# A change to a kernel

A Trainium2 kernel in Tile. Each change is traced through the code before it is run; then its result is given, and at the end why.

## The inputs

From the reference program:

~~~python
D_MODEL = 1024
BATCH = 1
SEQ = 1024
DEPTH = 2
GRID_W = 64
CTX_LEN = 256
N_EVEN = (DEPTH + 1) // 2
N_ODD = DEPTH // 2
DEEPNORM_ALPHA = (2 * DEPTH) ** 0.25
DEEPNORM_BETA = (8 * DEPTH) ** -0.25
LN_EPS = 1e-6
RMS_EPS = 1e-6
LRU_WIDTH = D_MODEL
LRU_HEADS = 16
LRU_HEAD_DIM = LRU_WIDTH // LRU_HEADS
CONV_W = 4
LRU_C = 8.0
FNET_GROUPS = 4
FNET_WIDTH = D_MODEL // 2
FNET_GROUP_DIM = FNET_WIDTH // FNET_GROUPS
MIX0_WIDTH = LRU_WIDTH + FNET_WIDTH
IN0_WIDTH = 2 * MIX0_WIDTH
MLA_HEADS = 16
Q_LORA = 256
KV_LORA = 128
QK_NOPE = 64
QK_ROPE = 32
V_DIM = 64
QK_DIM = QK_NOPE + QK_ROPE
MLA_WIDTH = MLA_HEADS * V_DIM
IN1_WIDTH = Q_LORA + KV_LORA + QK_ROPE + MLA_WIDTH
ROPE_PAIRS = QK_ROPE // 4
ROPE_THETA = 10000.0
ATTN_SCALE = QK_DIM ** -0.5
Q_BLOCK = 128
kernel_name = 'hybrid_rglru_fnet_mla_dit'
_drawn_inputs = setup_inputs
def setup_inputs(seed: int = 0) -> dict:
    key = jax.random.key(seed)
    keys = iter(jax.random.split(key, 40))
    def normal(shape, scale):
        return jax.random.normal(next(keys), shape, jnp.float32) * scale
    D = D_MODEL
    a0 = jax.random.uniform(next(keys), (N_EVEN, 2, LRU_WIDTH), jnp.float32, 0.9, 0.999)
    s = a0 ** (1.0 / LRU_C)
    lru_lambda = jnp.log(s) - jnp.log1p(-s)
    return {
        'x': normal((BATCH, SEQ, D), 1.0),
        'c': normal((BATCH, D), 1.0),
        'ctx': normal((BATCH, CTX_LEN, D), 1.0),
        'c_ctx': normal((D,), 1.0),
        'ada_w': normal((DEPTH, D, 3 * D), D ** -0.5),
        'ada_b': normal((DEPTH, 3 * D), 0.02),
        'ln_g': 1.0 + normal((DEPTH, D), 0.02),
        'ln_b': normal((DEPTH, D), 0.02),
        'w_in_rf': normal((N_EVEN, D, IN0_WIDTH), D ** -0.5),
        'conv_w': normal((N_EVEN, CONV_W, LRU_WIDTH), CONV_W ** -0.5),
        'conv_b': normal((N_EVEN, LRU_WIDTH), 0.02),
        'lru_gate_w': normal((N_EVEN, 2, 2, LRU_HEADS, LRU_HEAD_DIM, LRU_HEAD_DIM), LRU_HEAD_DIM ** -0.5),
        'lru_gate_b': normal((N_EVEN, 2, 2, LRU_WIDTH), 0.02),
        'lru_lambda': lru_lambda,
        'fnet_w': normal((N_EVEN, FNET_GROUPS, FNET_GROUP_DIM, FNET_GROUP_DIM), FNET_GROUP_DIM ** -0.5),
        'fnet_b': normal((N_EVEN, FNET_WIDTH), 0.02),
        'w_out_rf': normal((N_EVEN, MIX0_WIDTH, D), MIX0_WIDTH ** -0.5 * DEEPNORM_BETA),
        'w_in_mla': normal((N_ODD, D, IN1_WIDTH), D ** -0.5),
        'q_norm_g': 1.0 + normal((N_ODD, Q_LORA), 0.02),
        'kv_norm_g': 1.0 + normal((N_ODD, KV_LORA), 0.02),
        'w_uq': normal((N_ODD, Q_LORA, MLA_HEADS * QK_DIM), Q_LORA ** -0.5),
        'w_ukv': normal((N_ODD, KV_LORA, MLA_HEADS * (QK_NOPE + V_DIM)), KV_LORA ** -0.5),
        'w_out_mla': normal((N_ODD, MLA_WIDTH, D), MLA_WIDTH ** -0.5 * DEEPNORM_BETA),
    }
def setup_inputs(seed=0):
    import zlib
    import numpy as np
    out = dict(_drawn_inputs(seed))
    spreads = {}
    factors = {'lru_gate_b': 8.0, 'fnet_b': 8.0, 'q_norm_g': 8.0, 'kv_norm_g': 8.0}
    for name, (base, spread) in spreads.items():
        noise = np.random.default_rng([zlib.crc32(name.encode()), seed]).standard_normal(out[name].shape)
        drawn = base * np.exp(spread * noise) if base else spread * noise
        out[name] = jnp.asarray(drawn.astype(out[name].dtype))
    for name, factor in factors.items():
        out[name] = (out[name] * factor).astype(out[name].dtype)
    return out
~~~

## The kernel

This version passes the check below. Parts that the changes do not touch are left out, as marked.

~~~python
from contextlib import ExitStack
import numpy as np
import concourse.bass as bass
import concourse.tile as tile
from concourse import mybir
F32 = mybir.dt.float32
F32R = mybir.dt.float32r
AF = mybir.ActivationFunctionType
ALU = mybir.AluOpType
AX = mybir.AxisListType
PSUM = bass.MemoryType.PSUM
DRAM = bass.MemoryType.DRAM
P = 128
D = 1024
NC = 256
NL = 1024
T = NC + NL
KT = D // P
NT = T // P
H = 16
ALPHA = 4.0 ** 0.25
SCALE = 96.0 ** -0.5
LN_EPS = 1e-6
RMS_EPS = 1e-6
PB = 6
WA = 6
# ... lines 27 to 33 stand in the diff
GRP = {0: [(2, 4)], 1: [(0, 2, (0, 1, 2))], 2: [(0, 2, (3, 4, 5))], 3: [(0, 2, (6, 7)), (6, 4, (0,))], 4: [(6, 4, (1, 2, 3))], 5: [(6, 4, (4, 5, 6, 7))]}
WG = 6
WT = 3
W2 = 1
LAG = 2
UB = 3
AH = {0: (), 2: (0, 1, 2), 6: ()}
GL = {0: (0, 2, 4, 6), 2: (1, 3, 5, 7), 6: (1, 3, 5, 7)}
NW1 = 4
CH3 = ((0, 512), (512, 512), (1024, 256))
def _body(ctx, tc, ap, out, dbg=None):
    nc = tc.nc
    V, S, G, TE = nc.vector, nc.scalar, nc.gpsimd, nc.tensor
    dbg = dbg or {}
    def load(o, i):
        nc.sync.dma_start(out=o, in_=i)
    def f(x):
        return x.bitcast(F32)
    def pool(name, bufs=1, space=None, side=None):
        st = ExitStack()
# ... lines 54 to 56 left out
        p = st.enter_context(tc.tile_pool(name=name, bufs=bufs, reuse_waits="tile", **kw))
        return p, st.close
    def copy(eng, o, i):
        if eng is S:
            S.copy(out=o, in_=i)
        else:
            eng.tensor_copy(out=o, in_=i)
    def split(hi, lo, src, eh, el):
        copy(eh, hi, src)
        el.tensor_tensor(out=lo, in0=src, in1=f(hi), op=ALU.subtract)
    def mm3(o, lh, ll, rh, rl, start, stop):
        TE.matmul(o, lh, rh, start=start, stop=False)
        TE.matmul(o, lh, rl, start=False, stop=False)
        TE.matmul(o, ll, rh, start=False, stop=stop)
    const, const_c = pool("const")
    dram = ctx.enter_context(tc.tile_pool(name="dram", bufs=1, space=DRAM))
# ... lines 73 to 81 left out
    def vv(n, i=0, w=1):
        return vec[:, off[n] + i : off[n] + i + w]
    lam = vv("lam", 0, 16)
    vpos = const.tile([P, 16], F32, name="vpos")
    vneg = const.tile([P, 16], F32, name="vneg")
# ... lines 87 to 90 left out
    V.tensor_scalar(out=t0, in0=lam, scalar1=-1.0, scalar2=None, op0=ALU.mult)
    V.tensor_tensor(out=t1, in0=lam, in1=t0, op=ALU.min)
    S.activation(out=t1, in_=t1, func=AF.Exp)
    V.tensor_scalar(out=t2, in0=t1, scalar1=2.0, scalar2=None, op0=ALU.add)
    V.reciprocal(out=t2, in_=t2)
    V.tensor_tensor(out=t1, in0=t1, in1=t2, op=ALU.mult)
    V.tensor_tensor(out=t2, in0=t1, in1=t1, op=ALU.mult)
    NS = 8
    V.tensor_scalar(out=vneg, in0=t2, scalar1=2.0 / (2 * NS + 1), scalar2=2.0 / (2 * NS - 1), op0=ALU.mult, op1=ALU.add)
    for k in range(NS - 2, -1, -1):
        V.tensor_tensor(out=vneg, in0=vneg, in1=t2, op=ALU.mult)
        V.tensor_scalar(out=vneg, in0=vneg, scalar1=2.0 / (2 * k + 1), scalar2=None, op0=ALU.add)
    V.tensor_tensor(out=vneg, in0=vneg, in1=t1, op=ALU.mult)
    V.tensor_scalar(out=t0, in0=t0, scalar1=0.0, scalar2=None, op0=ALU.max)
    V.tensor_tensor(out=vpos, in0=vneg, in1=t0, op=ALU.add)
    V.tensor_scalar(out=vneg, in0=vpos, scalar1=-8.0, scalar2=None, op0=ALU.mult)
    V.tensor_scalar(out=vpos, in0=vpos, scalar1=8.0, scalar2=None, op0=ALU.mult)
# ... lines 108 to 112 left out
    def gtile(nm):
        return g_ps.tile([P, 512], F32, tag="g", name=nm)
    cond = const.tile([P, KT, 32], F32, name="cond")
    V.memset(cond, 0.0)
    cnd = const.tile([P, KT, 2], F32, name="cnd")
    load(cnd, ap["cond"])
    sgc = const.tile([P, KT, 2], F32, name="sgc")
    S.activation(out=sgc, in_=cnd, func=AF.Sigmoid)
    V.tensor_tensor(out=cond[:, :, 0:2], in0=cnd, in1=sgc, op=ALU.mult)
    mod = const.tile([P, 2, 2, 16], F32, name="mod")
    gate_dr = dram.tile([2, 2, D], F32, name="gate_dr")
    ut_p, ut_c = pool("ut", side="left")
    uh = [ut_p.tile([P, T], F32R, name=f"uh{k}") for k in range(KT)]
    ul = [ut_p.tile([P, T], F32R, name=f"ul{k}") for k in range(KT)]
    w_p, w_c = pool("w0", 2, side="left")
    ada_p, ada_c = pool("ada", side="right")
    def ada_mm(acc, w, kt, start, stop):
        for j in range(4):
            TE.matmul(acc[32 * j : 32 * j + 32, :], cond[:, kt, :], w[:, 512 * j : 512 * j + 512],
                      start=start, stop=stop, tile_position=(0, 32 * j))
# ... lines 133 to 148 stand in the diff
        for b in range(4):
            TE.transpose(tr[:, b, :], row[:, P * b : P * b + P], ident)
        bias = vv(f"adab{l}", 0, 16).rearrange("p (j b) -> p j b", b=4)
        for m in range(2):
            V.tensor_tensor(out=mod[:, l, m, :].rearrange("p (j b) -> p j b", b=4),
                            in0=tr.rearrange("p b (j r) -> p j b r", r=32)[:, :, :, m],
                            in1=bias, op=ALU.add)
        V.tensor_scalar(out=mod[:, l, :, 8:16], in0=mod[:, l, :, 8:16], scalar1=1.0, scalar2=None, op0=ALU.add)
    def ada_gate(row):
        gb = ada_p.tile([P, 512], F32, name="adagb")
        load(gb, ap["adab_g"])
        V.tensor_tensor(out=row, in0=row, in1=gb, op=ALU.add)
        for l in range(2):
            for hf in range(2):
                j = 2 * l + hf
# ... lines 164 to 169 stand in the diff
            w = a0_p.tile([P, 512], F32, tag="adaw", name=f"adaw0{h}{kt}")
            load(w, ap["ada_0"][h, kt])
            for j in range(4):
                mm = TE.matmul(acc[32 * j : 32 * j + 32, 0:P], cond[:, kt, :], w[:, P * j : P * j + P],
                               start=(kt == 0), stop=(kt == KT - 1), tile_position=(0, 32 * j))
            ada_end[h, kt] = mm.ins
        row = a0_p.tile([P, P], F32, tag="row", bufs=2, name=f"adarow0{h}")
        V.tensor_copy(out=row, in_=acc[:, 0:P])
        tr = gtile(f"adatr0{h}")
        TE.transpose(tr[:, 0:P], row, ident)
        bias = vv("adab0", 0, 16).rearrange("p (s h i) -> p s h i", s=2, i=2)
        for m in range(2):
            V.tensor_tensor(out=mod[:, 0, m, :].rearrange("p (s h i) -> p s h i", s=2, i=2)[:, :, h, :],
                            in0=tr[:, 0:P].rearrange("p (s i r) -> p s i r", s=2, r=32)[:, :, :, m],
                            in1=bias[:, :, h, :], op=ALU.add)
        V.tensor_scalar(out=mod[:, 0, :, 8 + 2 * h : 10 + 2 * h], in0=mod[:, 0, :, 8 + 2 * h : 10 + 2 * h],
                        scalar1=1.0, scalar2=None, op0=ALU.add)
    xt_p, xt_c = pool("xt", 3, side="right")
    def u0(kt):
        x = xt_p.tile([P, T], F32, tag="xt", name=f"xt{kt}")
        load(x, ap["x_cm"][:, kt, :])
        cuts = (0, NC, 512, T) if kt in CUT else (0, NC, T)
        for a, b in zip(cuts, cuts[1:]):
            m = 1 if b == NC else 0
            V.tensor_scalar(out=x[:, a:b], in0=x[:, a:b], scalar1=mod[:, 0, m, 8 + kt : 9 + kt],
                            scalar2=mod[:, 0, m, kt : kt + 1], op0=ALU.mult, op1=ALU.add)
        cuts = (0, 512, T) if kt in CUT else (0, T)
        for a, b in zip(cuts, cuts[1:]):
# ... lines 198 to 228 stand in the diff
        if c[0] == "a":
            ada_part(i)
        elif c[0] == "w":
            ws[12 - 12 * i] = w0_load(12 - 12 * i, S)
        else:
            u0(i)
    xt_c()
    a0_c()
    aw_p, aw_c = pool("adaw", 1, side="right")
    lru = None
    def silu_gate(m, p, work=()):
        z = in0(12 + m, work)
        sg = p.tile([P, T], F32, tag="sg", bufs=2 if p is lru else 1, name=f"sg{m}")
        S.activation(out=sg, in_=z[:, :T], func=AF.Sigmoid)
        V.tensor_tensor(out=sg, in0=sg, in1=z[:, :T], op=ALU.mult)
        return sg
# ... lines 245 to 340 stand in the diff
    fo_p, fo_c = pool("fo", side="left")
    ft_p, ft_c = pool("ft", side="right")
    fus = [ft_p.tile([P, T], F32, name=f"fu{i}") for i in range(2)]
    evs = ft_p.tile([P, 640], F32, name="ev")
    ods = ft_p.tile([P, 640], F32, name="od")
    fold = ft_p.tile([P, 4, 256], F32, name="fold")
    fw = ft_p.tile([P, 512], F32, name="fw")
    S.dma_start(out=fw, in_=ap["fw"])
    dft = [ft_p.tile([P, P], F32, name=n) for n in ("cosd", "sind")]
    for d, n in zip(dft, ("cosd", "sind")):
        S.dma_start(out=d, in_=ap[n])
    tabs = {}
    for n in ("cos_h", "cos_l", "sin_h", "sin_l"):
        t = ft_p.tile([P, 2, 2, 256], F32R, name=n)
        G.dma_start(out=t, in_=ap[n])
        tabs[n] = t
    tc_c = ft_p.tile([P, P], F32, name="cos_c")
    load(tc_c, ap["cos_c"])
    tc_s = ft_p.tile([P, P], F32, name="sin_c")
    load(tc_s, ap["sin_c"])
    alt = ft_p.tile([P, 256 + P], F32, name="alt")
# ... lines 362 to 368 stand in the diff
                TE.matmul(ps, d, fw, start=True, stop=True)
                S.copy(out=o, in_=ps)
        u, ev, od = fus[g % 2], evs, ods
        S.copy(out=u, in_=z[:, :T])
        cg, sgm = cw[:, P * g : P * g + P], sw[:, P * g : P * g + P]
        for s, b, n in ((0, 0, NC), (NC, NCH, NL)):
            fw_ = u[:, s + 1 : s + n // 2]
            bw_ = u[:, s + n - 1 : s + n // 2 : -1]
            V.tensor_tensor(out=ev[:, b + 1 : b + n // 2], in0=fw_, in1=bw_, op=ALU.add)
            V.tensor_tensor(out=od[:, b + 1 : b + n // 2], in0=fw_, in1=bw_, op=ALU.subtract)
        V.tensor_copy(out=ev[:, 0:1], in_=u[:, 0:1])
        V.memset(od[:, 0:1], 0.0)
        for i, (src, op) in enumerate(((ev, ALU.add), (ev, ALU.subtract), (od, ALU.subtract), (od, ALU.add))):
            V.tensor_tensor(out=fold[:, i, 1:256], in0=src[:, NCH + 1 : NCH + 256],
                            in1=src[:, NCH + 511 : NCH + 256 : -1], op=op)
        V.tensor_tensor(out=fold[:, 0, 0:1], in0=u[:, NC : NC + 1], in1=u[:, NC + NLH : NC + NLH + 1], op=ALU.add)
        V.tensor_tensor(out=fold[:, 1, 0:1], in0=u[:, NC : NC + 1], in1=u[:, NC + NLH : NC + NLH + 1], op=ALU.subtract)
        V.memset(fold[:, 2:4, 0:1], 0.0)
        mid = ft_p.tile([P, 4], F32, tag="mid", name=f"mid{g}")
        V.tensor_copy(out=mid[:, 0:1], in_=u[:, NCH : NCH + 1])
        V.tensor_copy(out=mid[:, 2:3], in_=ev[:, NCH + 256 : NCH + 257])
        for q, (s, n) in enumerate(((0, NC), (NC, NL))):
# ... lines 391 to 393 left out
            V.tensor_tensor(out=mid[:, 2 * q + 1 : 2 * q + 2], in0=pr[:, 0:1], in1=pr[:, 1:2], op=ALU.subtract)
        fo = fo_p.tile([P, T], F32, tag=f"fo{g}", name=f"fo{g}")
# ... lines 396 to 399 left out
        hl = {}
        def channel(n, f0, wt):
            def run():
                aps = gtile(f"aps{g}{n}")
                for i in range(4):
                    TE.matmul(aps[:, P * i : P * i + P], fold[:, f0 + i // 2, P * (i % 2) : P * (i % 2) + P], wt, start=True, stop=True)
                hi = ft_p.tile([P, 512], F32R, tag=f"{n}h", name=f"{n}h{g}")
                lo = ft_p.tile([P, 512], F32R, tag=f"{n}l", name=f"{n}l{g}")
                split(hi, lo, aps, S, V)
                hl[n] = (hi, lo)
            return run
        def small():
            cps = gtile(f"cps{g}")
            TE.matmul(cps[:, 0:P], ev[:, 0:NCH], cg, start=True, stop=True)
            TE.matmul(cps[:, P : 2 * P], od[:, 0:NCH], sgm, start=True, stop=True)
            TE.matmul(cps[:, 2 * P : 2 * P + 4], cg, mid, start=True, stop=True)
            TE.matmul(cps[:, 2 * P + 4 : 2 * P + 5], sgm, od[:, NCH + 256 : NCH + 257], start=True, stop=True)
            V.tensor_copy(out=cc, in_=cps[:, 0 : 2 * P])
            V.tensor_copy(out=mo, in_=cps[:, 2 * P : 2 * P + 5])
            V.tensor_scalar(out=al[:, 0:256], in0=alt[:, 0:256], scalar1=mo[:, 2:3], scalar2=vv("fnetb", g), op0=ALU.mult, op1=ALU.add)
            V.tensor_scalar(out=al[:, 256:], in0=alt[:, 256:], scalar1=mo[:, 0:1], scalar2=vv("fnetb", g), op0=ALU.mult, op1=ALU.add)
            V.tensor_scalar(out=fo[:, NCH : NCH + 1], in0=mo[:, 1:2], scalar1=(NC * P) ** -0.5, scalar2=vv("fnetb", g), op0=ALU.mult, op1=ALU.add)
            V.tensor_scalar(out=fo[:, NC + NLH : NC + NLH + 1], in0=mo[:, 3:4], scalar1=(NL * P) ** -0.5, scalar2=vv("fnetb", g), op0=ALU.mult, op1=ALU.add)
        def ctx_out():
            pc = gtile(f"pc{g}")
            TE.matmul(pc[:, 0:P], cc[:, 0:P], tc_c, start=True, stop=True)
            TE.matmul(pc[:, P : 2 * P], cc[:, P : 2 * P], tc_s, start=True, stop=True)
            V.tensor_tensor(out=al[:, 256:], in0=al[:, 256:], in1=pc[:, 0:P], op=ALU.add)
            V.tensor_tensor(out=fo[:, 0:NCH], in0=al[:, 256:], in1=pc[:, P : 2 * P], op=ALU.subtract)
            V.tensor_tensor(out=fo[:, NC - 1 : NCH : -1], in0=al[:, 257:], in1=pc[:, P + 1 : 2 * P], op=ALU.add)
        def seq(n, tn, nm):
            o = gtile(f"{nm}{g}")
            hi, lo = hl[n]
            for e in range(2):
                for i in range(2):
                    c = slice(256 * e + P * i, 256 * e + P * i + P)
                    mm3(o[:, 256 * e : 256 * e + 256], hi[:, c], lo[:, c],
# ... lines 437 to 442 left out
        def odd():
            pe, po = pes[0], seq("b", "sin", "po")
            V.tensor_tensor(out=fo[:, NC : NC + NLH : 2], in0=al[:, 0:256], in1=po[:, 0:256], op=ALU.subtract)
            V.tensor_tensor(out=fo[:, T - 2 : NC + NLH : -2], in0=al[:, 1:256], in1=po[:, 1:256], op=ALU.add)
            V.scalar_tensor_tensor(out=oo, in0=alt[:, 0:256], scalar=mo[:, 4:5], in1=po[:, 256:512], op0=ALU.mult, op1=ALU.add)
            V.scalar_tensor_tensor(out=fo[:, NC + 1 : NC + NLH : 2], in0=pe[:, 256:512], scalar=vv("fnetb", g), in1=oo,
                                   op0=ALU.add, op1=ALU.subtract)
            V.scalar_tensor_tensor(out=fo[:, T - 1 : NC + NLH : -2], in0=pe[:, 256:512], scalar=vv("fnetb", g), in1=oo,
                                   op0=ALU.add, op1=ALU.add)
            if "f" in dbg:
                load(dbg["f"][g], fo)
        nop = lambda: None
        return fo, [nop, nop, channel("a", 0, cg), channel("b", 2, sgm), small, even, odd, ctx_out]
    fos = []
    work = []
    for g in range(4):
        fo, work = fourier(g, work)
        fos.append(fo)
    sgs = []
    for g in range(4):
        sg = silu_gate(8 + g, fo_p, work)
        if g == 0:
            ft_c()
            wo_p, wo_c = pool("wo", 2, side="right")
            woh = [wo_p.tile([P, D], F32R, bufs=1, name=f"woh{k}") for k in range(WA)]
            wol = [wo_p.tile([P, D], F32R, bufs=1, name=f"wol{k}") for k in range(WA)]
            work = []
        V.tensor_tensor(out=sg, in0=sg, in1=fos[g], op=ALU.mult)
        (G if g > 1 else nc.sync).dma_start(out=y_dr[8 + g], in_=sg)
        def wo_load(k):
            r = w_p.tile([P, D], F32, tag="w", name=f"woraw{k}")
            load(r, ap["wo0"][:, k, :])
            split(woh[k], wol[k], r, S, V)
        if g:
            for k in spread(list(range(WA)), 3, g - 1):
                wo_load(k)
    ya = {}
    def y_load(t, p):
        yr = p.tile([P, 8, P], F32, tag="w" if p is w_p else "yr", name=f"yra{t}")
# ... lines 482 to 484 left out
        split(yh, yl, yr, S, G)
        ya[t] = (yh, yl)
    y_load(TOK[0], w_p)
    y_load(TOK[1], w_p)
# ... lines 489 to 498 left out
    def w1_load(k, p, tag, eh, el):
# ... lines 500 to 502 left out
        w1h[k] = q.tile([P, 416], F32R, bufs=1, name=f"w1h{k}")
        w1l[k] = q.tile([P, 416], F32R, bufs=1, name=f"w1l{k}")
        split(w1h[k], w1l[k], w, eh, el)
    for k in range(WA, 12):
        r = raw_p.tile([P, D], F32, tag="yr", name=f"woraw{k}")
        load(r, ap["wo0"][:, k, :])
        woh.append(raw_p.tile([P, D], F32R, bufs=1, name=f"woh{k}"))
        wol.append(raw_p.tile([P, D], F32R, bufs=1, name=f"wol{k}"))
        split(woh[k], wol[k], r, S, V)
    gbc = [raw_p.tile([P, D], F32, bufs=1, name=f"gbc{m}") for m in range(2)]
# ... lines 513 to 516 left out
    def layer_norm(h, o, p, nm):
        st = p.tile([P, 2, 6], F32, tag="st", name=f"st{nm}")
# ... lines 519 to 521 left out
        V.bn_aggr(out=mv, in_=st.rearrange("p a b -> p (a b)"))
        rs = p.tile([P, 1], F32, tag="rs", name=f"rs{nm}")
        S.activation(out=rs, in_=mv[:, 1:2], func=AF.Sqrt, bias=epsl)
        V.reciprocal(out=rs, in_=rs)
        V.tensor_scalar(out=o, in0=h, scalar1=mv[:, 0:1], scalar2=rs, op0=ALU.subtract, op1=ALU.mult)
    for n, t in enumerate(TOK):
# ... lines 528 to 543 left out
        ps = y_ps.tile([P, D], F32, tag="y", name=f"y{t}")
# ... lines 545 to 550 left out
        V.tensor_tensor(out=h, in0=gbc[m], in1=ps, op=ALU.mult)
        V.scalar_tensor_tensor(out=h, in0=x, scalar=ALPHA, in1=h, op0=ALU.mult, op1=ALU.add)
# ... lines 553 to 563 left out
        V.tensor_tensor(out=f1[:, m, 0, :], in0=vv("lng", 0, 8), in1=mod[:, 1, m, 8:16], op=ALU.mult)
        V.tensor_tensor(out=f1[:, m, 1, :], in0=vv("lnb", 0, 8), in1=mod[:, 1, m, 8:16], op=ALU.mult)
        V.tensor_tensor(out=f1[:, m, 1, :], in0=f1[:, m, 1, :], in1=mod[:, 1, m, 0:8], op=ALU.add)
# ... lines 567 to 589 left out
    def wg_split(m, eh, el):
        w = wraw.pop(m)
        wh = ub(f"wgh{m}").rearrange("p (k c) -> p k c", k=KT)
        wl = ub(f"wgl{m}").rearrange("p (k c) -> p k c", k=KT)
# ... lines 594 to 606 left out
    def u1_group(t0, nt, ks=range(KT)):
        m = 1 if t0 < 2 else 0
        for k in ks:
            ps = t_ps.tile([P, 512], F32, tag="tr", name=f"tr{t0}{k}")
# ... lines 611 to 615 left out
            hi, lo = (uch[k], ucl[k]) if m else (u1h[k][:, c], u1l[k][:, c])
# ... lines 617 to 624 left out
    def in1(t):
        ps = e_ps.tile([P, 512], F32, tag="in1", name=f"in1_{t}")
# ... lines 627 to 647 left out
        S.activation(out=rs[:, i0:2], in_=rs[:, i0:2], func=AF.Sqrt, bias=epsr)
        V.reciprocal(out=rs[:, i0:2], in_=rs[:, i0:2])
# ... lines 650 to 719 left out
        S.copy(out=KR1[64:96, :], in_=kr_t[64:96, :])
        V.tensor_tensor(out=KR1[96:128, :], in0=kr_t[64:96, :], in1=f(KR1)[64:96, :], op=ALU.subtract)
# ... lines 722 to 731 left out
    def prep_quad(q):
        w = pr_p.tile([P, 2, 3, P], F32, tag="wq", name=f"wq{q}")
        load(w, ap["wq"][q])
        wh = pr_p.tile([P, 2, 3, P], F32R, tag="wqh", name=f"wqh{q}")
        wl = pr_p.tile([P, 2, 3, P], F32R, tag="wql", name=f"wql{q}")
# ... lines 737 to 772 left out
    def prep_v(q):
        kh, kl = quad[q][2:4]
        def run(t):
            def r():
                quad[q][6] = vt[q % 2]
                pv = m_ps.tile([P, 512], F32, tag="m", name=f"pv{q}{t}")
                for i in range(2):
                    c = slice(P * (t + i), P * (t + i) + P)
                    mm3(pv[:, 256 * i : 256 * i + 256], kvh[:, c], kvl[:, c], kh[:, 256:512], kl[:, 256:512], True, True)
                S.copy(out=quad[q][6][:, t : t + 2, :].rearrange("p a b -> p (a b)"), in_=pv)
            return r
        return [run(t) for t in range(0, NT, 2)]
    def prep_pair(p):
        q, i = divmod(p, 2)
        wh, wl, kh, kl, roth, rotl, v = quad[q]
        b = p % 2
        def qn(hf):
            def run():
                c = slice(512 * hf, 512 * hf + 512)
                pq = m_ps.tile([P, 512], F32, tag="m", name=f"pq{p}{hf}")
                for k in range(2):
                    mm3(pq, wh[:, k, i, :], wl[:, k, i, :], qnh[k][:, c], qnl[k][:, c], k == 0, k == 1)
                split(Qh[b][:, c], Ql[b][:, c], pq, S, V)
# ... lines 796 to 802 left out
        def kn(a0, n):
            def run():
                pk = m_ps.tile([P, 512], F32, tag="m", name=f"pk{p}{a0}")
                mm3(pk[:, :n], kh[:, P * i : P * i + P], kl[:, P * i : P * i + P], kvh[:, a0 : a0 + n], kvl[:, a0 : a0 + n], True, True)
                split(Kh[b][:, a0 : a0 + n], Kl[b][:, a0 : a0 + n], pk[:, :n], S, V)
            return run
        return [qr] + [kn(a0, n) for a0, n in CH3] + [qn(0), qn(1)]
    def max_pass(p):
        nm = pr_p.tile([P, 2, 8], F32, tag="nm", bufs=2, name=f"nm{p}")
        b = p % 2
        m3s = {}
        def unit(t, i):
            def run():
                if i == 0:
                    m3s[t] = pr_p.tile([P, 2, 3], F32, tag="m3", bufs=3, name=f"m3{p}{t}")
                a0, n = CH3[i]
                ps = [m_ps.tile([P, 512], F32, tag="m", name=f"mx{p}{t}{i}{a}") for a in range(2)]
                for q, k, st in ((Qh[b], Kh[b], True), (R1[b], KR1, False)):
                    for a in range(2):
                        r = slice(64 * a, 64 * a + 64)
                        TE.matmul(ps[a][:, :n], q[r, P * t : P * t + P], k[r, a0 : a0 + n], start=st, stop=not st)
                for a in range(2):
                    V.tensor_reduce(out=m3s[t][:, a, i : i + 1], in_=ps[a][:, :n], axis=AX.X, op=ALU.max)
                if i == 2:
                    V.tensor_reduce(out=nm[:, :, t], in_=m3s[t], axis=AX.X, op=ALU.max)
# ... lines 828 to 838 left out
    order.enter_context(tc.manual_schedule(engines={e.engine for e in (TE, V, S, G)}))
    nop = lambda: None
    w3, r6 = prep_quad(0)
    work = ([lambda: [u() for u in w3]] + [nop] * WT + [lambda: trq(TOKE[-1]), rotary_keys] + [nop] * W2
            + r6 + prep_pair(0) + max_pass(0) + prep_v(0))
    step = 0
    for m in range(8):
        if m + 1 < 8:
            wg_dma(m + 1)
        wh, wl = wgs.pop(m)
        for q in range(2):
            ps = s_ps.tile([P, 2, 512], F32, tag="s", name=f"in1g{m}{q}")[:, 0, :]
# ... lines 851 to 858 left out
            sg = eg_p.tile([P, 512], F32, tag="sg1", name=f"sg1_{m}{q}")
# ... lines 860 to 870 left out
    def wo1_high(k):
        if k < 2:
            hi, lo = (lat_p.tile([P, D], F32R, tag=f"qn{x}{k}", name=f"w1o{x}{k}") for x in "hl")
        elif k == 2:
            hi, lo = (lat_p.tile([P, T], F32R, tag=f"kv{x}", name=f"w1o{x}{k}")[:, :D] for x in "hl")
        else:
            hi, lo = ((we_p if k == 3 else f1_p).tile([P, D], F32R, bufs=1, name=f"w1o{x}{k}") for x in "hl")
        w1o[k], w1p[k] = hi, lo
        S.copy(out=hi, in_=raws[k])
    def wo1_low(k):
        G.tensor_tensor(out=w1p[k], in0=raws[k], in1=f(w1o[k]), op=ALU.subtract)
        if k + 2 < 8:
            wo1_load(k + 2)
    at, at_c = pool("at", side="right")
# ... lines 885 to 887 left out
    def attend(p, hf, kt, st):
# ... lines 889 to 891 left out
        if kt == 0:
            st["sg"] = at.tile([P, 512], F32, tag="sgt", bufs=2, name=f"sgt{p}{hf}")
# ... lines 894 to 900 left out
        ps = s_ps.tile([P, 2, 512], F32, tag="s", name=f"s{p}{hf}{kt}")
# ... lines 902 to 907 left out
        S.activation(out=es, in_=ps, func=AF.Exp, scale=SCALE)
# ... lines 909 to 921 left out
    def finish(p, hf, st):
# ... lines 923 to 926 left out
            V.tensor_tensor(out=st["sg"], in0=st["sg"], in1=st["o"], op=ALU.mult)
# ... lines 928 to 936 left out
        def piece(b):
            def run():
                d = slice(P * b, P * b + P)
                V.reciprocal(out=st["ri"][:, d], in_=st["ri"][:, d])
            return run
        def last():
            V.tensor_tensor(out=st["sg"], in0=st["ri"], in1=st["sg"], op=ALU.mult)
# ... lines 944 to 957 left out
        G.tensor_tensor(out=x, in0=x, in1=ln0[:, 0, :], op=ALU.mult)
        G.tensor_tensor(out=x, in0=x, in1=ln0[:, 1, :], op=ALU.add)
# ... lines 960 to 962 left out
    for p in range(8):
        near = [[] for _ in range(2 * NT)]
        far = [[] for _ in range(2 * NT)]
        if p < 7:
# ... lines 967 to 983 left out
            elif p < 6:
                w3, r6 = prep_quad(p // 2 + 1)
                for g, u in zip((3, 4, 5, 8, 9, 10, 13, 14, 15), w3 + r6):
                    far[g].append(u)
        else:
            pr_c()
            f1_p, f1_c = pool("fin1", 2, side="left")
            g1 = f1_p.tile([P, D], F32, bufs=1, name="g1bc")
            load(g1, gate_dr[1][0:1, :].to_broadcast([P, D]))
            ln0 = f1_p.tile([P, 2, D], F32, bufs=1, name="ln0")
            load(ln0, ap["lnw0"].to_broadcast([P, 2, D]))
        if p > 5:
            for k in range(4 * (p - 6), 4 * (p - 6) + 4):
                g = 5 + 4 * k if p == 6 else 3 * k - 10
                far[g].append(lambda k=k: wo1_high(k))
                far[g + 1].append(lambda k=k: wo1_low(k))
            if p == 6:
                near[3] += [lambda k=k: wo1_load(k) for k in range(2)]
        for hf in range(2):
            st = {}
            for kt in range(NT):
# ... lines 1005 to 1011 left out
                for u in tail.get(kt, ()):
# ... lines 1013 to 1020 left out
    def out1(oh, ol, ps, pieces, group, work={}):
        for k in range(8):
            for u in work.get(k, ()):
                u()
            for a, b in ((oh, w1o), (oh, w1p), (ol, w1o)):
                for i in group:
                    TE.matmul(ps[i], a[:, k, :], b[k][:, pieces[i]],
                              start=(k == 0 and a is oh and b is w1o), stop=(k == 7 and a is ol))
    H2 = [slice(0, 512), slice(512, D)]
# ... lines 1030 to 1034 left out
    for kt in sorted(tail)[2:]:
        for u in tail[kt]:
            u()
    order.close()
    at_c()
    fp, fc = pool("fin", 2, side="right")
    ln1 = fp.tile([P, 2, D], F32, bufs=1, name="ln1")
    load(ln1, ap["lnw1"].to_broadcast([P, 2, D]))
    for t in range(8):
        oh, ol = os_.pop(t) if t in os_ else o_load(t)
        x = xs.pop(t) if t in xs else residual(t)
        h = fp.tile([P, D], F32, tag="h", name=f"hf{t}")
        cuts = (0, 512, D) if t < 7 else LC
        pieces = [slice(a, b) for a, b in zip(cuts, cuts[1:])]
        if t < 7:
            y = f_ps.tile([P, D], F32, tag="y", name=f"yf{t}") if t else y0
            ps = [y[:, c] for c in pieces]
        else:
            ps = [m_ps.tile([P, 512], F32, tag="m", name=f"yf{t}{i}")[:, : c.stop - c.start] for i, c in enumerate(pieces)]
        st = fp.tile([P, len(pieces), 6], F32, tag=f"st{len(pieces)}", name=f"stb{t}")
        for group in (range(len(pieces)),) if t < 7 else [(i,) for i in range(len(pieces))]:
            if t:
                out1(oh, ol, ps, pieces, group)
            for i in group:
                c = pieces[i]
                V.tensor_tensor(out=h[:, c], in0=g1[:, c], in1=ps[i], op=ALU.mult)
# ... lines 1061 to 1063 left out
        V.bn_aggr(out=mv, in_=st.rearrange("p a b -> p (a b)"))
        rs = fp.tile([P, 1], F32, tag="rs", name=f"rsb{t}")
        S.activation(out=rs, in_=mv[:, 1:2], func=AF.Sqrt, bias=epsl)
        V.reciprocal(out=rs, in_=rs)
        for hf in range(2):
            c = slice(512 * hf, 512 * hf + 512)
            V.scalar_tensor_tensor(out=h[:, c], in0=h[:, c], scalar=mv[:, 0:1], in1=ln1[:, 0, c], op0=ALU.subtract, op1=ALU.mult)
# ... lines 1071 to 1081 left out
VEC = (("lam", 16), ("adab0", 16), ("adab1", 16), ("convw", 32), ("convb", 8), ("gateb", 32), ("fnetb", 4),
       ("lng", 8), ("lnb", 8), ("qng", 2), ("kvng", 1))
def _round12(x):
    b = np.ascontiguousarray(x, np.float32).view(np.uint32).astype(np.uint64)
    b = (b + 0x7FF + ((b >> 12) & 1)) & 0xFFFFF000
    return b.astype(np.uint32).view(np.float32)
def _constants():
    c = {"ident": np.eye(P, dtype=np.float32)}
    d = np.arange(P)
    ph = 2 * np.pi * ((d[:, None] * d[None, :]) % P) / P
    c["cosd"], c["sind"] = np.cos(ph).astype(np.float32), np.sin(ph).astype(np.float32)
    def seq(n):
        i = np.arange(n // 2)
        ph = 2 * np.pi * ((i[:, None] * i[None, :]) % n) / n
        s = (n * P) ** -0.5
        return np.cos(ph) * s, np.sin(ph) * s
    for n, t in zip(("cos", "sin"), seq(NL)):
        t = t[:256].reshape(2, P, 256, 2).transpose(1, 3, 0, 2)
        hi = _round12(t)
        for e, x in (("h", hi), ("l", _round12(t - hi))):
            c[f"{n}_{e}"] = np.ascontiguousarray(x)
    for n, t in zip(("cos", "sin"), seq(NC)):
        c[f"{n}_c"] = t.astype(np.float32)
    alt = np.concatenate([(-1.0) ** np.arange(256) * (NL * P) ** -0.5, (-1.0) ** np.arange(P) * (NC * P) ** -0.5])
    c["alt"] = np.tile(alt.astype(np.float32), (P, 1))
    inv = (np.float32(10000.0) ** (-np.arange(8, dtype=np.float32) / np.float32(8))).astype(np.float32)
    n = np.arange(NL)
    ang = np.stack([(n // 64).astype(np.float32)[:, None] * inv, (n % 64).astype(np.float32)[:, None] * inv], 1)
    cs, sn = np.cos(ang).astype(np.float32), np.sin(ang).astype(np.float32)
    rc = np.stack([cs, cs], 2).reshape(NL, 32)
    rs = np.stack([-sn, sn], 2).reshape(NL, 32)
    c["ropec_tm"] = np.ascontiguousarray(rc.reshape(8, P, 32).transpose(1, 0, 2))
    c["ropes_tm"] = np.ascontiguousarray(rs.reshape(8, P, 32).transpose(1, 0, 2))
    c["ropec_cm"] = np.ascontiguousarray(np.tile(rc.T, (4, 1)))
    c["ropes_cm"] = np.ascontiguousarray(np.tile(rs.T, (4, 1)))
    return c
def _layout(x, c, ctx, c_ctx, ada_w, ada_b, ln_g, ln_b, w_in_rf, conv_w, conv_b, lru_gate_w, lru_gate_b,
            lru_lambda, fnet_w, fnet_b, w_out_rf, w_in_mla, q_norm_g, kv_norm_g, w_uq, w_ukv, w_out_mla):
    a = dict(_constants())
    def cm(v):
        return np.asarray(v).reshape(-1, P).T
    tok = np.concatenate([ctx[0], x[0]], 0)
    a["x_cm"] = tok.T.reshape(KT, P, T).transpose(1, 0, 2)
    a["x_tm"] = tok.reshape(NT, P, D)
    a["cond"] = np.stack([cm(c[0]), cm(c_ctx)], -1)
    a["ada_1"] = ada_w[1, :, :2048].reshape(KT, P, 2048)
    a0 = ada_w[0, :, :2048].reshape(KT, P, 2, 4, 256)
    a["ada_0"] = a0.transpose(3, 0, 1, 2, 4).reshape(4, KT, P, 512)
    a["ada_g"] = np.concatenate([ada_w[l, :, 2048:].reshape(KT, P, 1024) for l in range(2)], 2)
    gb = np.zeros((P, 512), np.float32)
    for j in range(4):
        gb[32 * j : 32 * j + 2] = ada_b[j // 2, 2048 + 512 * (j % 2) : 2560 + 512 * (j % 2)]
    a["adab_g"] = gb
    vec = {
        "lam": np.concatenate([cm(lru_lambda[0, d]) for d in range(2)], 1),
# ... lines 1137 to 1154 stand in the diff
    a["lnw1"] = np.stack([ln_g[1], ln_b[1]])[None]
    w1 = w_in_mla[0]
    a["w1s"] = w1[:, :416].reshape(KT, P, 416).transpose(1, 0, 2)
    a["w1g"] = w1[:, 416:].reshape(KT, P, 8, P).transpose(2, 1, 0, 3)
    wq = w_uq[0].reshape(2, P, 4, 4, 96)
    nope = wq[..., :64].reshape(2, P, 4, 2, P)
    rope = wq[..., 64:].reshape(2, P, 4, 1, P)
    a["wq"] = np.concatenate([nope, rope], 3).transpose(2, 1, 0, 3, 4)
    wk = w_ukv[0].reshape(P, 4, 4, 128)
    a["wkv"] = np.concatenate([wk[..., :64].reshape(P, 4, 256), wk[..., 64:].reshape(P, 4, 256)], 2).transpose(1, 0, 2)
    a["wo1"] = w_out_mla[0].reshape(8, P, D).transpose(1, 0, 2)
    return {k: np.ascontiguousarray(v) for k, v in a.items()}
def kernel(**inputs):
    import concourse.bacc as _bacc
    from concourse.bass_utils import run_bass_kernel_spmd as _run
    arrays = _layout(**{k: np.asarray(v) for k, v in inputs.items()})
# ... lines 1171 to 1176 left out
    with tile.TileContext(nc) as tc, ExitStack() as ctx:
# ... lines 1178 to 1180 left out
~~~

## The check

Each version is built for the chip and then run in the instruction-level simulator with its race detector on. The run must end, and the outputs must be finite and agree with the reference within bounds. A version can fail by a data race, a semaphore race, a deadlock, NaN or inf, wrong values, a read of memory that it has not written, or a refusal by the build. The simulator fills memory that was never written with NaN and refuses most reads of bytes that still belong to an earlier tile. Tile gives a tile its slot at its first write; tiles of one tag take their slots in the order in which the code first writes them, while other ready work may be reordered; a deadlock over slots is found when the kernel is built. The race detector takes semaphore waits and drains, with what follows from them, as order. Queue order serves between TensorE's matmuls and transposes, except in the row-tile case below; on another engine it does not order a compute instruction's write after an earlier compute instruction's read, whatever the distance. It also counts as data races, when nothing orders them, two engines on one PSUM bank and 32-partition quadrant, reads included; two matmuls from different row tiles of one tiling mode into one bank and quadrant; and two Pool instructions in which different Q7 cores both read or both write the same 16 partitions, the cores being counted from each operand's start partition. A wait on an engine's compute instruction covers its earlier compute instructions. Most reads of SBUF or PSUM bytes last written under another tensor's name are refused, padding included.

## Change 1, to the kernel above

~~~diff
--- before.py
+++ after.py
@@ -27,7 +27,6 @@
 LC = (0, 512, 768, D)
 IA = {(12, 4): (3, 7), (0, 4): (3, 7)}
 CUT = (0, 1)
-PD = {0: 8, 1: 8}
 ORD = "a0 w0 u0 u1 a1 w1 u2 u3 a2 u4 u5 a3 u6 u7"
 TOK = (2, 3, 4, 5, 6, 7, 8, 9, 0, 1)
 TOKE = (2, 3, 4, 5, 0, 1, 6, 7, 8, 9)
@@ -133,16 +132,18 @@
     def ada_units(src, row, nm):
         us = []
         for kt in range(KT):
+            def dma(kt=kt):
+                adaw[nm, kt] = aw_p.tile([P, 2048], F32, tag="adaw", name=f"adaw{nm}{kt}")
+                load(adaw[nm, kt], src[kt])
             def u(kt=kt):
-                w = aw_p.tile([P, 2048], F32, tag="adaw", name=f"adaw{nm}{kt}")
-                load(w, src[kt])
+                w = adaw.pop((nm, kt))
                 acc = gtile(f"ada{nm}{kt}")
                 ada_mm(acc, w, kt, True, True)
                 if kt == 0:
                     V.tensor_copy(out=row, in_=acc)
                 else:
                     V.tensor_tensor(out=row, in0=row, in1=acc, op=ALU.add)
-            us.append(u)
+            us.append((dma, u))
         return us
     def ada_mod(l, row):
         tr = gtile(f"adatr{l}").rearrange("p (b c) -> p b c", b=4)
@@ -164,6 +165,7 @@
                 load(gate_dr[l][:, 512 * hf : 512 * hf + 512], row[32 * j : 32 * j + 2, :])
     a0_p, a0_c = pool("adaw0", 8, side="right")
     ada_end = {}
+    adaw = {}
     def ada_part(h):
         acc = gtile(f"ada0{h}")
         for kt in range(KT):
@@ -198,31 +200,43 @@
             split(uh[kt][:, a:b], ul[kt][:, a:b], x[:, a:b], S, V)
     row1 = ada_p.tile([P, 512], F32, name="adarow1")
     rowg = ada_p.tile([P, 512], F32, name="adarowg")
-    ada_work = ada_units(ap["ada_1"], row1, "m") + [lambda: ada_mod(1, row1)]
-    ada_work += ada_units(ap["ada_g"], rowg, "g") + [lambda: ada_gate(rowg)]
+    ada_work = ada_units(ap["ada_1"], row1, "m") + [(None, lambda: ada_mod(1, row1))]
+    ada_work += ada_units(ap["ada_g"], rowg, "g") + [(None, lambda: ada_gate(rowg))]
     y_dr = dram.tile([12, P, T], F32, name="y_dr")
     def spread(work, n, i):
         return work[len(work) * i // n : len(work) * (i + 1) // n]
-    def in0(m, work=()):
+    def in0(m, work=(), at=None):
         wh, wl = ws.pop(m) if m in ws else w0_load(m)
         z = z_ps.tile([P, 1536], F32, tag="z", name=f"z{m}")
         for kt in range(KT):
             with tc.issue_after(ada_end[IA[m, kt]]) if (m, kt) in IA else ExitStack():
-                for wi, ui in ((wh, uh), (wh, ul), (wl, uh)):
+                for i, (wi, ui) in enumerate(((wh, uh), (wh, ul), (wl, uh))):
                     for a, n in CH3:
                         TE.matmul(z[:, a : a + n], wi[:, kt, :], ui[kt][:, a : a + n],
                                   start=(kt == 0 and ui is uh and wi is wh),
                                   stop=(kt == KT - 1 and wi is wl))
+                    for u in at.get(3 * kt + i, ()) if at else ():
+                        u()
             for u in spread(work, KT, kt):
                 u()
         return z
-    def w0_load(m, eh=V):
-        w = w_p.tile([P, KT, P], F32, tag="w", name=f"w0_{m}")
-        load(w, ap["w0"][m])
+    wr = {}
+    def w0_dma(m):
+        wr[m] = w_p.tile([P, KT, P], F32, tag="w", name=f"w0_{m}")
+        load(wr[m], ap["w0"][m])
+    def w0_high(m, eh=V):
         wh = w_p.tile([P, KT, P], F32R, tag="wh", name=f"w0h_{m}")
         wl = w_p.tile([P, KT, P], F32R, tag="wl", name=f"w0l_{m}")
-        split(wh, wl, w, eh, G)
-        return wh, wl
+        copy(eh, wh, wr[m])
+        ws[m] = wh, wl
+    def w0_low(m):
+        wh, wl = ws[m]
+        G.tensor_tensor(out=wl, in0=wr.pop(m), in1=f(wh), op=ALU.subtract)
+    def w0_load(m, eh=V):
+        w0_dma(m)
+        w0_high(m, eh)
+        w0_low(m)
+        return ws[m]
     ws = {}
     for c in ORD.split():
         i = int(c[1])
@@ -245,96 +259,171 @@
     def put(m, y):
         load(y_dr[m], y)
     lru, lru_c = pool("lru", side="right")
-    def conv(j, work=()):
-        z = in0(j, work)
-        xc = lru.tile([P, T], F32, tag="xc", bufs=2, name=f"xc{j}")
-        S.activation(out=xc, in_=z[:, :T], func=AF.Identity, scale=vv("convw", 4 * j + 1), bias=vv("convb", j))
-        for k in (0, 2, 3):
-            for s, e in ((0, NC), (NC, T)):
-                lo, hi = max(s, s + 1 - k), min(e, e + 1 - k)
-                V.scalar_tensor_tensor(out=xc[:, lo:hi], in0=z[:, lo + k - 1 : hi + k - 1],
-                                       scalar=vv("convw", 4 * j + k), in1=xc[:, lo:hi], op0=ALU.mult, op1=ALU.add)
-        gw = lru.tile([P, 4, P], F32, tag="gw", name=f"gw{j}")
-        load(gw, ap["gw"][j])
-        gh = lru.tile([P, 4, P], F32R, tag="gh", name=f"gh{j}")
-        gl = lru.tile([P, 4, P], F32R, tag="gl", name=f"gl{j}")
-        split(gh, gl, gw, V, G)
-        xh = lru.tile([P, T], F32R, tag="xh", name=f"xh{j}")
-        xl = lru.tile([P, T], F32R, tag="xl", name=f"xl{j}")
-        split(xh, xl, xc, V, V)
-        return xc, gh, gl, xh, xl
+    CUTS = [(k, max(lo, lo + 1 - k), min(e, e + 1 - k)) for k in (0, 2, 3) for lo, e in ((0, NC), (NC, T))]
+    zc, xcs, gws, gt, th, aa, hls, sgs_ = {}, {}, {}, {}, {}, {}, {}, {}
+    def conv_bias(j):
+        xcs[j] = lru.tile([P, T], F32, tag="xc", bufs=2, name=f"xc{j}")
+        S.activation(out=xcs[j], in_=zc[j][:, :T], func=AF.Identity, scale=vv("convw", 4 * j + 1), bias=vv("convb", j))
+    def conv_taps(j, cuts):
+        xc = xcs[j]
+        for k, lo, hi in cuts:
+            V.scalar_tensor_tensor(out=xc[:, lo:hi], in0=zc[j][:, lo + k - 1 : hi + k - 1],
+                                   scalar=vv("convw", 4 * j + k), in1=xc[:, lo:hi], op0=ALU.mult, op1=ALU.add)
+    def gw_dma(j):
+        gws[j] = lru.tile([P, 2, P], F32, tag="gw", name=f"gw{j}")
+        load(gws[j], ap["gw"][j])
+    def gw_split(j):
+        gh = lru.tile([P, 2, P], F32R, tag="gh", name=f"gh{j}")
+        gl = lru.tile([P, 2, P], F32R, tag="gl", name=f"gl{j}")
+        split(gh, gl, gws[j], V, G)
+        gws[j] = gh, gl
+    def x_split(j, part):
+        if part == 0:
+            hls[j] = [lru.tile([P, T], F32R, tag=f"x{c}", name=f"x{c}{j}") for c in "hl"]
+            V.tensor_copy(out=hls[j][0], in_=xcs[j])
+        else:
+            V.tensor_tensor(out=hls[j][1], in0=xcs[j], in1=f(hls[j][0]), op=ALU.subtract)
     def lt(nm):
         return lru.tile([P, T], F32, tag="lt", bufs=9, name=nm)
-    def gate_units(j, c):
-        xc, gh, gl, xh, xl = c
-        gt = {}
-        us = []
+    def gates(j, d, c):
+        def run():
+            a, n = CH3[c]
+            if c == 0:
+                for g in range(2):
+                    gt[j, d, g] = lt(f"gate{d}{g}_{j}")
+            gh, gl = gws[j]
+            xh, xl = hls[j]
+            ps = [gtile(f"gps{j}{d}{c}{h}") for h in range(2)]
+            for i, (w, x) in enumerate(((gh, xh), (gh, xl), (gl, xh))):
+                for h in range(2):
+                    r = slice(64 * h, 64 * h + 64)
+                    TE.matmul(ps[h][:, :n], w[r, d, :], x[r, a : a + n], start=(i == 0), stop=(i == 2))
+            for h in range(2):
+                for g in range(2):
+                    r = slice(64 * g, 64 * g + 64)
+                    S.activation(out=gt[j, d, g][64 * h : 64 * h + 64, a : a + n], in_=ps[h][r, :n], func=AF.Sigmoid,
+                                 bias=vv("gateb", 4 * j + 2 * h + d)[r, :])
+        return run
+    def chain(j):
+        c = {}
+        def tanh(d):
+            th[j, d] = lt(f"th{d}_{j}")
+            S.activation(out=th[j, d], in_=gt[j, d, 0], func=AF.Tanh, scale=vpos[:, 8 * d + j : 8 * d + j + 1])
+        def exp(d):
+            aa[j, d] = lt(f"aa{d}_{j}")
+            S.activation(out=aa[j, d], in_=gt[j, d, 0], func=AF.Exp, scale=vneg[:, 8 * d + j : 8 * d + j + 1])
+        def square(d):
+            S.activation(out=gt[j, d, 0], in_=aa[j, d], func=AF.Square)
+        def beta(d):
+            V.scalar_tensor_tensor(out=th[j, d], in0=gt[j, d, 0], scalar=1.0, in1=th[j, d], op0=ALU.add, op1=ALU.mult)
+        def root(d):
+            S.activation(out=th[j, d], in_=th[j, d], func=AF.Sqrt)
+        def drive(d):
+            G.tensor_tensor(out=gt[j, d, 1], in0=gt[j, d, 1], in1=xcs[j], op=ALU.mult)
+        def scaled(d):
+            V.tensor_tensor(out=gt[j, d, 1], in0=gt[j, d, 1], in1=th[j, d], op=ALU.mult)
+        def scan(d):
+            r, i, a = th[j, d], gt[j, d, 1], aa[j, d]
+            if d == 0:
+                c1, c2, e = slice(0, NC), slice(NC, T), slice(NC - 1, NC)
+            else:
+                c1, c2, e = slice(NC - 1, None, -1), slice(T - 1, NC - 1, -1), slice(0, 1)
+            V.tensor_tensor_scan(out=r[:, c1], data0=a[:, c1], data1=i[:, c1], initial=0.0, op0=ALU.mult, op1=ALU.add)
+            V.tensor_tensor_scan(out=r[:, c2], data0=a[:, c2], data1=i[:, c2], initial=r[:, e], op0=ALU.mult, op1=ALU.add)
+        def both():
+            G.tensor_tensor(out=th[j, 0], in0=th[j, 0], in1=th[j, 1], op=ALU.add)
+            if "hs" in dbg:
+                load(dbg["hs"][j], th[j, 0])
+        def gated():
+            sg = sgs_.pop(j)
+            V.tensor_tensor(out=sg, in0=sg, in1=th[j, 0], op=ALU.mult)
+            put(j, sg)
+        for n, u in (("tanh", tanh), ("exp", exp), ("square", square), ("beta", beta), ("root", root),
+                     ("drive", drive), ("scaled", scaled), ("scan", scan)):
+            for d in range(2):
+                c[n, d] = lambda u=u, d=d: u(d)
+        c["both"], c["gated"] = both, gated
+        return c
+    def silu(j, part):
+        if part == 0:
+            sgs_[j] = lru.tile([P, T], F32, tag="sg", bufs=2, name=f"sg{j}")
+            S.activation(out=sgs_[j], in_=zc[12 + j][:, :T], func=AF.Sigmoid)
+        else:
+            V.tensor_tensor(out=sgs_[j], in0=sgs_[j], in1=zc[12 + j][:, :T], op=ALU.mult)
+    zc[12] = in0(12)
+    silu(0, 0)
+    silu(0, 1)
+    zc[0] = in0(0)
+    conv_bias(0)
+    conv_taps(0, CUTS)
+    gw_dma(0)
+    gw_split(0)
+    x_split(0, 0)
+    x_split(0, 1)
+    w0_load(1)
+    ada_work[0][0]()
+    order0 = ExitStack()
+    order0.enter_context(tc.manual_schedule(engines={e.engine for e in (TE, V, S, G)}))
+    def ada_next():
+        _, u = ada_work.pop(0)
+        u()
+        if ada_work and ada_work[0][0]:
+            ada_work[0][0]()
+    ch = {}
+    def slots0(j):
+        w = {p: [] for p in range(48)}
+        def put_(p, *us):
+            w[p] += us
+        ch[j] = chain(j)
+        c, b = ch[j], ch.get(j - 1)
+        A, B = j + 1, 13 + j
+        if j < 7:
+            put_(0, lambda: w0_dma(B), lambda: gw_dma(A))
+            put_(4, lambda: w0_high(B), lambda: w0_low(B))
+        if b:
+            put_(0, b["square", 1])
+            put_(1, b["beta", 0])
+            put_(2, b["root", 0])
+            put_(3, b["beta", 1])
+            put_(4, b["root", 1])
+            put_(5, b["scaled", 0], b["scan", 0])
+            put_(6, b["scaled", 1], b["scan", 1])
+            put_(7, lambda: silu(j, 0))
+            put_(11, lambda: silu(j, 1))
+            put_(12, b["both"])
+            put_(21, b["gated"])
+        us = [gates(j, d, k) for d in range(2) for k in range(3)]
+        for p, u in zip(UNITS[0 if j == 0 else 1 if j < 7 else 2], us):
+            put_(p, u)
+        if j == 7:
+            return w
+        put_(25 if j == 0 else 21, c["drive", 0])
+        put_(24, lambda: conv_bias(A))
+        put_(25, lambda: conv_taps(A, CUTS[:2]))
+        put_(28, lambda: conv_taps(A, CUTS[2:]))
+        put_(24, lambda: w0_dma(j + 2) if j < 6 else w0_dma(8))
+        put_(30, lambda: w0_high(j + 2 if j < 6 else 8), lambda: w0_low(j + 2 if j < 6 else 8))
+        put_(35, c["drive", 1], lambda: x_split(A, 0), lambda: x_split(A, 1), lambda: gw_split(A))
+        for p in (37, 41, 45):
+            put_(p, lambda: ada_next() if ada_work else None)
+        put_(36, c["tanh", 0], c["tanh", 1])
+        put_(39, c["exp", 0])
+        put_(42, c["exp", 1])
+        put_(46, c["square", 0])
+        return w
+    UNITS = ((16, 21, 24, 27, 31, 34), (10, 15, 20, 23, 29, 34), (8, 12, 15, 17, 20, 23))
+    for j in range(7):
+        w = slots0(j)
+        zc[j + 1] = in0(j + 1, at={p: w[p] for p in range(24)})
+        zc[13 + j] = in0(13 + j, at={p: w[24 + p] for p in range(24)})
+    z8 = in0(8, at=slots0(7))
+    order0.close()
+    c = ch[7]
+    for n in ("drive", "tanh", "exp", "square", "beta", "root", "scaled", "scan"):
         for d in range(2):
-            for g in range(2):
-                for a, n in CH3:
-                    def u(d=d, g=g, a=a, n=n):
-                        if a == 0:
-                            gt[d, g] = lt(f"gate{d}{g}_{j}")
-                        ps = gtile(f"gps{j}{d}{g}{a}")
-                        i = 2 * d + g
-                        mm3(ps[:, :n], gh[:, i, :], gl[:, i, :], xh[:, a : a + n], xl[:, a : a + n], True, True)
-                        S.activation(out=gt[d, g][:, a : a + n], in_=ps[:, :n], func=AF.Sigmoid, bias=vv("gateb", 4 * j + i))
-                    us.append(u)
-        return us, gt
-    def lru_chain(j, xc, gt):
-        hs = []
-        th, aa = [], []
-        for d in range(2):
-            th.append(lt(f"th{d}_{j}"))
-            S.activation(out=th[d], in_=gt[d, 0], func=AF.Tanh, scale=vpos[:, 8 * d + j : 8 * d + j + 1])
-        for d in range(2):
-            aa.append(lt(f"aa{d}_{j}"))
-            S.activation(out=aa[d], in_=gt[d, 0], func=AF.Exp, scale=vneg[:, 8 * d + j : 8 * d + j + 1])
-        for d in range(2):
-            G.tensor_tensor(out=gt[d, 1], in0=gt[d, 1], in1=xc, op=ALU.mult)
-        for d in range(2):
-            S.activation(out=gt[d, 0], in_=aa[d], func=AF.Square)
-            V.scalar_tensor_tensor(out=th[d], in0=gt[d, 0], scalar=1.0, in1=th[d], op0=ALU.add, op1=ALU.mult)
-        for d in range(2):
-            S.activation(out=th[d], in_=th[d], func=AF.Sqrt)
-        for d in range(2):
-            r, i, a, t = gt[d, 0], gt[d, 1], aa[d], th[d]
-            V.tensor_tensor(out=i, in0=i, in1=t, op=ALU.mult)
-            if d == 0:
-                V.tensor_tensor_scan(out=r[:, 0:NC], data0=a[:, 0:NC], data1=i[:, 0:NC],
-                                     initial=0.0, op0=ALU.mult, op1=ALU.add)
-                V.tensor_tensor_scan(out=r[:, NC:T], data0=a[:, NC:T], data1=i[:, NC:T],
-                                     initial=r[:, NC - 1 : NC], op0=ALU.mult, op1=ALU.add)
-            else:
-                c = slice(NC - 1, None, -1)
-                l = slice(T - 1, NC - 1, -1)
-                V.tensor_tensor_scan(out=r[:, c], data0=a[:, c], data1=i[:, c],
-                                     initial=0.0, op0=ALU.mult, op1=ALU.add)
-                V.tensor_tensor_scan(out=r[:, l], data0=a[:, l], data1=i[:, l],
-                                     initial=r[:, 0:1], op0=ALU.mult, op1=ALU.add)
-            hs.append(r)
-        G.tensor_tensor(out=hs[0], in0=hs[0], in1=hs[1], op=ALU.add)
-        if "hs" in dbg:
-            load(dbg["hs"][j], hs[0])
-        return hs[0]
-    aw1 = spread(ada_work, 8, 0)
-    sg0 = silu_gate(0, lru)
-    cv = conv(0, aw1[:1])
-    nop = lambda: None
-    for j in range(8):
-        us, gt = gate_units(j, cv)
-        a1 = spread(ada_work, 8, j) if j else aw1[1:]
-        if j < 7:
-            pad = [nop] * PD.get(j, 0)
-            nxt = conv(j + 1, pad + us[:8] + a1[:1] + us[8:])
-            h = lru_chain(j, cv[0], gt)
-            sg = silu_gate(j, lru, a1[1:]) if j else sg0
-        else:
-            sg = silu_gate(j, lru, us + a1)
-            h = lru_chain(j, cv[0], gt)
-        V.tensor_tensor(out=sg, in0=sg, in1=h, op=ALU.mult)
-        put(j, sg)
-        cv = nxt
+            c[n, d]()
+    c["both"]()
+    c["gated"]()
     lru_c()
     aw_c()
     ada_c()
@@ -362,7 +451,7 @@
     load(alt, ap["alt"])
     NLH, NCH = NL // 2, NC // 2
     def fourier(g, work=()):
-        z = in0(8 + g, work)
+        z = in0(8 + g, work) if g else z8
         if g == 0:
             for d, o, n in zip(dft, (cw, sw), "cs"):
                 ps = gtile(f"dft_{n}")
@@ -1137,18 +1226,13 @@
         "adab0": cm(ada_b[0, :2048]), "adab1": cm(ada_b[1, :2048]),
         "convw": conv_w[0].reshape(4, 8, P).transpose(2, 1, 0).reshape(P, 32),
         "convb": cm(conv_b[0]),
-        "gateb": lru_gate_b[0].reshape(4, 8, P).transpose(2, 1, 0).reshape(P, 32),
+        "gateb": lru_gate_b[0].reshape(2, 2, 8, 2, 64).transpose(1, 4, 2, 3, 0).reshape(P, 32),
         "fnetb": cm(fnet_b[0]), "lng": cm(ln_g[0]), "lnb": cm(ln_b[0]),
         "qng": cm(q_norm_g[0]), "kvng": cm(kv_norm_g[0]),
     }
     a["vec"] = np.concatenate([vec[n] for n, _ in VEC], 1)
     a["w0"] = w_in_rf[0].reshape(KT, P, 24, P).transpose(2, 1, 0, 3)
-    gw = np.zeros((8, P, 4, P), np.float32)
-    for j in range(8):
-        for h in range(2):
-            s = slice(64 * h, 64 * h + 64)
-            gw[j, s, :, s] = lru_gate_w[0].reshape(4, H, 64, 64)[:, 2 * j + h].transpose(1, 0, 2)
-    a["gw"] = gw
+    a["gw"] = lru_gate_w[0].reshape(2, 2, 8, 2, 64, 64).transpose(2, 3, 4, 0, 1, 5).reshape(8, P, 2, P)
     a["fw"] = fnet_w[0].transpose(1, 0, 2).reshape(P, 512)
     a["wo0"] = w_out_rf[0].reshape(12, P, D).transpose(1, 0, 2)
     a["lnw0"] = np.stack([ln_g[0], ln_b[0]])[None]
~~~

### Trace

1. The hunks, in order.
 - `PD` is removed.
 - `ada_units` yields `(dma, u)` pairs through a dict `adaw`; tag "adaw" has one buffer in `aw_p`.
 - `in0` gains `at`, which calls units after each of its 24 (kt, i) positions.
 - `w0_load` is split into `w0_dma`, `w0_high` and `w0_low`, over tags "w", "wh", "wl" with two buffers each.
 - The LRU block is rewritten as units in slots 0..47 under `manual_schedule`. Gates use 64-row matmuls into two "g" tiles, "lt" keeps 9 buffers, "gw/gh/gl" shrink to [P,2,P], and the scan writes `th`.
 - `fourier(0)` takes `z8`.
 - `gateb` and `gw` get new host layouts.

2. Is the gate algebra the same? Old `gw[j, s, i, s]` held head 2j+h, with i = 2d+g. The new axes (d,g,j,h,in,out), transposed by (2,3,4,0,1,5), become (j,h,in,d,g,out). So partition = 64h+in, middle index d, column = 64g+out. `TE.matmul(ps[h][:, :n], w[r, d, :], x[r, a : a + n]...)` with r = 64h.. contracts one head's 64 channels and puts gate g at rows 64g... The old zero blocks contributed nothing. The terms gh·xh, gh·xl, gl·xh are the old three, in the old order.
 Bias: (d,g,j,h,o) transposed by (1,4,2,3,0) is (g,o,j,h,d), giving partition 64g+o and column 4j+2h+d. That matches `vv("gateb", 4 * j + 2 * h + d)[r, :]` with r = 64g... The output goes to `gt[j, d, g][64 * h : 64 * h + 64]`, the original channel order. The values agree.

3. Is the ScalarE operand set legal? Input and bias both start at 64g, and the output starts at 64h, with 64 partitions each. Each operand has its own start address. The different-start-quadrant hazard in the Trainium skill's VectorE page concerns two SBUF inputs of a VectorE op. Here the input is in PSUM, the bias in SBUF, and the engine is ScalarE. Every start is a multiple of 64.

4. Do the row tiles collide? Head 0 is row tile 0 and head 1 is row tile 64. `ps = [gtile(...) for h in range(2)]` gives two separate live PSUM tiles, each 512 fp32 = one bank, so the two row tiles never share a bank while live. This matters because the Trainium skill's PSUM page says different row tiles may not write one bank and quadrant at the same time.
 On reuse, one `ada` tile may flip which bank ps[0] gets. The next writer of a bank waits for its earlier reader (ScalarE or VectorE), which itself waited for the matmuls, so order follows through the reader. The pool depth is in a left-out line; the unit needs two tiles, both requested before either is read. With `z` at 1536 × 4 = 6144 B = 3 banks, the z accumulations are in other banks, and a gate's `start` clears only its own.

5. "lt", 9 buffers, 8 tiles per j, first written in the order gt00, gt01, gt10, gt11, th0, th1, aa0, aa1. In trip j=1 the first unit is at position 10 (`UNITS[1]`). Of j=0's tiles, by position 6 beta and the scans have finished with gt00 (1), gt10 (3), gt01 and aa0 (5), gt11 and aa1 (6). Only th0 (to 21) and th1 (to 12) live on.
 Under strict rotation tile i needs i−9. gt01 of j=1 needs gt00 (position 1); gt10 at 23 needs gt01 (5); gt11 needs gt10; th0 at 36 needs gt11; th1 needs th0, last read by `gated` at 21; aa0 needs th1. All are earlier in program order. For j=7 the first unit is at 8, still after 6. No cycle.

6. Are the units ordered as data needs? For j=0 the units are at 16,21,24 | 27,31,34, with drive0 at 25. For a middle j they are at 10,15,20 | 23,29,34, with drive0 at 21. drive1 is at 35, tanh at 36, exp at 39 and 42, square0 at 46, square1 at 0 of the next trip. Then come beta 1/3, root 2/4, scaled and scan 5/6, both 12, gated 21. For j=7 units end at 23, within `in0(8)`, and the rest follows `order0.close()`. Each reader follows its writer.

7. Single-buffer tags: `gw_split(A)` and `x_split(A)` at 35 replace gh, gl, xh, xl, last read by the unit at 34. `gw_dma(A)` at 0 needs gw of j, consumed at 35 of the trip before, or in the prelude. "xc" has two buffers: `conv_bias(A)` at 24 needs xc of j−1, last read by its drive1 in the previous trip. "sg" has two: `silu(2, 0)` at 7 of trip 2 needs sg0, stored after 21 of trip 1. All earlier.

8. z tiles, in the order 12, 0, 1, 13, 2, 14, …, 7, 19, 8. If two are held (the count is left out), z1 needs z12 (`silu(0, 1)`, prelude), z13 needs z0 (prelude taps), z2 needs z1 (taps at 28 of trip 0), and z14 at position 24 of trip 1 needs z13, read at 7 and 11 of that trip. z8 needs z7, tapped at 28 of trip 6; later z9 needs z19, read at 11 of trip 7. `zc[j + 1]` is assigned before the second `in0`, whose position 24 reads it. `silu(j, ·)` reads `zc[12 + j]`, stored by trip j−1.

9. Weights: prelude 12, 0, 1. Trip 0 makes 13 at 0/4 and 2 at 24/30. wh13 takes wh0's slot, free after `in0(0)`; wh2 takes wh1's, free after `in0(1)`. Trip 6 makes 19, then 8. Each is in `ws` when `w0_low` reads it, since `in0(m)` pops only later. Matrices 1..8 and 13..19 are all covered.

10. Ada units: the first DMA is explicit; `ada_next` pops, runs, then issues the next DMA if there is one. After m7 comes `(None, mod)`; after mod, g0's DMA is issued. There are 18 entries against 21 calls, guarded by `if ada_work`. The DMA's slot is released by a unit already run, and each DMA stores its entry in `adaw` before its unit pops it, so no KeyError or cycle arises.

11. Same-engine write after read: does `scan` overwrite `th` while `scaled` on VectorE still reads it? The scan's `data1=i[:, c1]` is what `scaled` wrote, so its wait on that write covers the read too. `square` writes gt0 after tanh and exp read it on ScalarE; it reads aa, whose exp comes after the tanh of both d. The second scan's `initial=r[:, e]` reads the first's result and is tracked by Tile. All GpSimd operands start at partition 0, so no cores cross.

12. PSUM readers: `conv_bias` (ScalarE) and the taps (VectorE) both read z; the taps read xc, which the bias wrote, so they are ordered. The two `silu` parts are ordered through sg in the same way. `CUTS` reproduces the old bounds (k=0, then 2 and 3). z8 is held until `S.copy(out=u, in_=z[:, :T])`, with no further z request in between. SBUF shrinks: gw, gh and gl halve and the other tags keep their counts.

13. Names: `nop` is defined inside `fourier` and again before its later use; no printed line reads `PD`, `conv` or `lru_chain`. A second `manual_schedule` region is opened and closed before the later one; nothing printed ties them together.

14. No fault was found. The riskiest new access is the paired row-tile gate write. It closes on `ps = [gtile(f"gps{j}{d}{c}{h}") for h in range(2)]`, which gives each row tile its own bank. The residual risk is in the left-out pool sizes and the scheduler region. Forecast: the version passes.

Verdict before the run: it passes the check (chance of passing: 85 in 100).

### Result

The version passed the check.

## Why change 1 passed

A near version read memory that it had not written, or went out of bounds:

~~~text
RuntimeError: Attempt to read data for sbuf tensor gate01_0_687 (id: 103) accessed memory that's potentially conflicting with
  - adaw034_398 (line 172, 
~~~

From that version to this one:

~~~diff
--- before.py
+++ after.py
@@ -398,5 +398,5 @@
         if j == 7:
             return w
-        put_(21, c["drive", 0])
+        put_(25 if j == 0 else 21, c["drive", 0])
         put_(24, lambda: conv_bias(A))
         put_(25, lambda: conv_taps(A, CUTS[:2]))
~~~

The easiest place to break was `drive` of trip 0. `UNITS[0]` starts `(16, 21, 24, ...`, so the three direction-0 gate units run at 16, 21 and 24 and fill columns 0–511, 512–1023 and 1024–1279 (`CH3`) of `gt[0, 0, 1]`. `drive(0)` multiplies the whole of that tile by `xcs[j]`, so it has to come after position 24. `put_(25 if j == 0 else 21, c["drive", 0])` does that. Trips 1 to 6 use `(10, 15, 20, ...)`, so 21 is already late enough there; trip 7 returns before this line and calls its drive after all its units.

The near version put the direction-0 drive of trips 0 to 6 at 21. In trip 0 it then ran after the second unit and before the third, reading columns 1024–1279 before anything had written them. The message names that tile, `gate01_0` (direction 0, gate 1, j 0), and the earlier tile `adaw034`, from `a0_p`, closed by `a0_c()` before `lru` opened. Only this line differs.

The rule comes from the check's statement and the message: most reads of bytes still belonging to an earlier tile are refused, and this one was. Tile orders a read after writes already issued; it cannot supply one that the code issues later.

On a chip. No chip run of this version is shown, and a pass in the simulator leaves that open.

The trace in hindsight. Step 6 decided it: it set "16,21,24" beside "drive0 at 25" for trip 0, and 10, 15, 20 beside 21 for the middle trips, which is exactly the ordering that the near version broke. Step 14 named the paired row-tile write as the riskiest access instead; step 4 closes that one by two separate tiles. Steps 4 and 8 rested on left-out pool depths for `g` and `z`, and step 13 left the second `manual_schedule` region open; the pass settles those for the build and the simulator.

To carry over. When units are placed by hand at numbered positions and one trip uses a different position table, compare each whole-tile reader's position with the last partial writer's in every table, the first trip's included.
